# A change to a kernel

A Trainium2 kernel in raw Bass. Each change is traced through the code before it is run; then its result is given, and at the end why.

## The inputs

From the reference program:

~~~python
D_MODEL = 1024
BATCH = 1
SEQ = 1024
DEPTH = 2
DEC_BATCH = 1
DEC_SEQ = 64
PAST_LEN = 512
CHUNK = 64
QBLK = 128
N_A = DEPTH // 2
N_B = DEPTH - N_A
H_A = 8
DK_A = 64
DV_A = 2 * DK_A
QA = H_A * 2 * DK_A
H_B = 16
KV_B = 4
G_B = H_B // KV_B
DH_B = 64
D_FF = 2816
CONV_W = 3
PLE_DIM = 256
N_BUCKETS = 32
MAX_DIST = 128
EPS = 1e-6
NEG = -1e30
kernel_name = "yoco_diffattn_fox_stream_step"
_drawn_inputs = setup_inputs
def setup_inputs(seed: int = 0) -> dict:
    key = jax.random.key(seed)
    ks = jax.random.split(key, 32)
    def nrm(k, shape, scale):
        return jax.random.normal(k, shape, jnp.float32) * scale
    D = D_MODEL
    return {
        'x_prompt': nrm(ks[0], (BATCH, SEQ, D), 1.0),
        'x_sample': nrm(ks[1], (DEC_BATCH, DEC_SEQ, D), 1.0),
        'p_prompt': nrm(ks[2], (DEPTH, BATCH, SEQ, PLE_DIM), 1.0),
        'p_sample': nrm(ks[3], (DEPTH, DEC_BATCH, DEC_SEQ, PLE_DIM), 1.0),
        'cache_a_k': nrm(ks[4], (N_A, DEC_BATCH, H_A, PAST_LEN, 2 * DK_A), 1.0),
        'cache_a_v': nrm(ks[5], (N_A, DEC_BATCH, H_A, PAST_LEN, DV_A), 1.0),
        'cache_b_k': nrm(ks[6], (DEC_BATCH, KV_B, PAST_LEN, DH_B), 1.0),
        'cache_b_v': nrm(ks[7], (DEC_BATCH, KV_B, PAST_LEN, DH_B), 1.0),
        'cache_b_logf': jax.nn.log_sigmoid(nrm(ks[8], (DEC_BATCH, H_B, PAST_LEN), 1.0) + 2.0),
        'state_ffn_conv': nrm(ks[9], (DEPTH, DEC_BATCH, CONV_W - 1, 2 * D_FF), 1.0),
        'attn_norm': 1.0 + nrm(ks[10], (DEPTH, D), 0.01),
        'w_qkv_a': nrm(ks[11], (N_A, D, 3 * QA), D ** -0.5),
        'lambda_qk': nrm(ks[12], (N_A, 4, DK_A), 0.1),
        'subln_a': 1.0 + nrm(ks[13], (N_A, DV_A), 0.01),
        'w_o_a': nrm(ks[14], (N_A, H_A * DV_A, D), (H_A * DV_A) ** -0.5),
        'rel_bias': nrm(ks[15], (N_BUCKETS, H_A), 0.5),
        'kv_norm': 1.0 + nrm(ks[16], (D,), 0.01),
        'w_kvf_b': nrm(ks[17], (D, 2 * KV_B * DH_B + H_B), D ** -0.5),
        'b_f': 2.0 + nrm(ks[18], (H_B,), 0.1),
        'w_q_b': nrm(ks[19], (N_B, D, H_B * DH_B), D ** -0.5),
        'w_o_b': nrm(ks[20], (N_B, H_B * DH_B, D), (H_B * DH_B) ** -0.5),
        'ffn_norm': 1.0 + nrm(ks[21], (DEPTH, D), 0.01),
        'w_ffn_in': nrm(ks[22], (DEPTH, D, 2 * D_FF), D ** -0.5),
        'ffn_conv_w': nrm(ks[23], (DEPTH, CONV_W, 2 * D_FF), CONV_W ** -0.5),
        'ffn_conv_b': nrm(ks[24], (DEPTH, 2 * D_FF), 0.01),
        'w_ffn_out': nrm(ks[25], (DEPTH, D_FF, D), D_FF ** -0.5),
        'ple_norm': 1.0 + nrm(ks[26], (DEPTH, D), 0.01),
        'w_ple_gate': nrm(ks[27], (DEPTH, D, D), D ** -0.5),
        'w_ple_proj': nrm(ks[28], (DEPTH, PLE_DIM, D), PLE_DIM ** -0.5),
        'final_norm': 1.0 + nrm(ks[29], (D,), 0.01),
    }
def setup_inputs(seed=0):
    import zlib
    import numpy as np
    out = dict(_drawn_inputs(seed))
    spreads = {}
    factors = {'cache_b_logf': 28.199,
     'attn_norm': 4.536,
     'subln_a': 7.956,
     'kv_norm': 23.065,
     'ffn_norm': 5.054,
     'ffn_conv_b': 7.19,
     'ple_norm': 64.0,
     'final_norm': 34.438,
     'cache_a_k': 8.0,
     'cache_a_v': 8.0,
     'cache_b_k': 3.498,
     'cache_b_v': 5.118,
     'b_f': 3.295}
    for name, (base, spread) in spreads.items():
        noise = np.random.default_rng([zlib.crc32(name.encode()), seed]).standard_normal(out[name].shape)
        drawn = base * np.exp(spread * noise) if base else spread * noise
        out[name] = __import__('jax').numpy.asarray(drawn.astype(out[name].dtype))
    for name, factor in factors.items():
        out[name] = (out[name] * factor).astype(out[name].dtype)
    return out
~~~

## The kernel

This version passes the check below. Parts that the changes do not touch are left out, as marked.

~~~python
from contextlib import ExitStack
import numpy as np
import concourse.bass as bass
from concourse import mybir
F32 = mybir.dt.float32
F32R = mybir.dt.float32r
ALU = mybir.AluOpType
ACT = mybir.ActivationFunctionType
AX = mybir.AxisListType
P = 128
D = 1024
KT = D // P
TP, TS = 1024, 64
T = TP + TS
PAST = 512
DFF = 2816
NFF = DFF // P
NU = 2 * NFF
# ... lines 19 to 26 left out
NK = TP + PAST + TS
RELW = 384
CHUNK = 1024
A_CHUNKS, A_JOBS = 8, 6 * 2 + 2 * 11
F_GROUPS = NFF // 2
F_CHUNKS, F_JOBS = 4 + 2, 8 + 22
# ... lines 33 to 35 left out
def plan():
    at, c, g = {}, 0, 0
    for name, dc, dg in (
        ("A", 4 * A_CHUNKS, 4 * A_JOBS),
        ("F0", F_GROUPS * F_CHUNKS, F_GROUPS * F_JOBS),
# ... lines 41 to 43 left out
        ("F1", F_GROUPS * F_CHUNKS, F_GROUPS * F_JOBS),
        ("P1", P_CHUNKS, P_JOBS),
    ):
        at[name] = (c, g)
        c, g = c + dc, g + dg
    at["end"] = (c, g)
    return at
# ... lines 51 to 62 left out
ADDS = {"A": 0, "F0": 96, "B": 96 + 24 * F_GROUPS, "F1": 192 + 24 * F_GROUPS}
GS = {"A": group_starts("A"), "B": group_starts("B")}
# ... lines 65 to 72 left out
def program(nc, x_prompt, x_sample, p_prompt, p_sample, cache_a_k, cache_a_v, cache_b_k, cache_b_v,
# ... lines 74 to 77 left out
    at = plan()
    ctx = ExitStack()
    with ctx:
# ... lines 81 to 89 left out
        w_raw = [place(W0 + CHUNK * s, [P, CHUNK]) for s in range(2)]
        w_hi = [place(W0 + CHUNK * (2 + s), [P, CHUNK], F32R) for s in range(2)]
        w_lo = [place(W0 + CHUNK * (4 + s), [P, CHUNK], F32R) for s in range(2)]
        C0 = W0 + 6 * CHUNK
# ... lines 94 to 111 left out
        zero = small[:, 26:27]
# ... lines 113 to 155 left out
        bias_hi = place(PA + 7552 + T, [P, 256], F32R)
        bias_lo = place(PA + 7808 + T, [P, 256], F32R)
        osq = place(PA + 8064 + T, [P, P])
        END = PA + 8192 + T
        q_both = place(S0, [P, 2, T], F32R)
        q_pick = place(S0 + 2 * T, [P, 2, T], F32R)
        k_twice = place(S0 + 4 * T, [P, NK], F32R)
        k_gates = place(S0 + 6784, [P, NK], F32R)
        v_both = place(S0 + 6784 + NK, [P, 13, P], F32R)
        PB = S0 + 6784 + NK + 13 * P
        bT_hi = place(PB, [P, 2, 512], F32R)
        bT_lo = place(PB + 1024, [P, 2, 512], F32R)
        p_b = [[place(PB + 2048 + 2048 * s + 1024 * m, [P, 1024]) for m in range(2)] for s in range(2)]
        p_b.append([place(S0 + 4 * T + NK, [P, 768]), place(PB + 6144 + 2 * T, [P, 768])])
        vb_raw = place(PB + 4096, [P, 13, DHB])
        kdup = place(PB + 2048, [P, 13, P])
        o_rawb = place(PB + 6144, [P, 2, T])
        ff_hi = [place(S0 + 4 * T * b, [P, 2, T], F32R) for b in range(2)]
        ff_lo = [place(S0 + 4 * T * b + 2 * T, [P, 2, T], F32R) for b in range(2)]
        ubuf = [place(S0 + 8 * T + 1096 * s, [P, T + 4]) for s in range(2)]
        cg = place(S0 + 8 * T + 2192, [P, T + 2])
        cv = place(S0 + 8 * T + 2192 + 1096, [P, T + 2])
        sig = place(S0 + 8 * T + 2192 + 2192, [P, T + 2])
        ffr = place(S0 + 8 * T + 2192 + 2192, [P, T + 2])
        tail_rows = place(S0 + 8 * T, [88, 2, P])
        ptok = place(S0 + 4 * T, [P, 9, PLE])
        pj = place(S0 + 4 * T, [P, KT, T])
        gate = place(S0 + 12 * T, [P, 3, 384])
        kvtok = place(S0, [P, 4, 9, P])
        kvraw = [place(S0 + 4608 + T * s, [P, T]) for s in range(2)]
        F0 = S0 + 6784 + NK
        fb = [place(F0 + T * s, [16, T]) for s in range(6)]
        c_first = place(F0 + T, [16, NK], F32R)
        lcat = place(N0 + 2 * T, [16, PAST + TS])
        yb = place(H0, [P, KT, T])
        ytok = [place(S0 + 1024 * s, [P, D]) for s in range(4)]
        assert 4 * max(END, N0 + 4 * T, PB + 6144 + 2 * T + 768) + base <= nc.sbuf_usable_end, (
            4 * max(END, N0 + 4 * T) + base, nc.sbuf_usable_end)
        ps = ctx.enter_context(nc.psum_tensor("ps", [P, 8, 512], F32))
        psf = ps[:, :, :].rearrange("p a b -> p (a b)")
        rel_dram = nc.dram_tensor("rel_rows_dram", [P, 8, RELW], F32, kind="Internal")
        def sem(name):
            return ctx.enter_context(nc.semaphore(name))
        rows_loaded, consts_loaded = sem("rows_loaded"), sem("consts_loaded")
        rows_turned, rows_kept = sem("rows_turned"), sem("rows_kept")
        rel_widened, rel_made, rel_copied, rel_stored = sem("rel_widened"), sem("rel_made"), sem("rel_copied"), sem("rel_stored")
        setup_v, setup_a, setup_g = sem("setup_v"), sem("setup_a"), sem("setup_g")
# ... lines 203 to 209 stand in the diff
        q_high, qkv_kept = sem("q_high"), sem("qkv_kept")
        k_high, k_low, v_high, v_low = sem("k_high"), sem("k_low"), sem("v_high"), sem("v_low")
        side_loaded, side_high, side_low = sem("side_loaded"), sem("side_high"), sem("side_low")
        bias_masked = sem("bias_masked")
        k_stored, v_stored = sem("k_stored"), sem("v_stored")
        t_done, t_high, t_free = sem("t_done"), sem("t_high"), sem("t_free")
        s_done, max_done, exp_done = sem("s_done"), sem("max_done"), sem("exp_done")
        rz_done, ratio_done, diff_done = sem("rz_done"), sem("ratio_done"), sem("diff_done")
        pv_done, o_done, osq_done, orstd_done, on_done = sem("pv_done"), sem("o_done"), sem("osq_done"), sem("orstd_done"), sem("on_done")
        ot_done, ot_kept = sem("ot_done"), sem("ot_kept")
        act_high, act_low = sem("act_high"), sem("act_low")
        add_done = sem("add_done")
        u_kept, pad_set, conv_step, sig_done = sem("u_kept"), sem("pad_set"), sem("conv_step"), sem("sig_done")
        gated, ff_made, ff_high, ff_low = sem("gated"), sem("ff_made"), sem("ff_high"), sem("ff_low")
        tail_turned, tail_kept, conv_stored = sem("tail_turned"), sem("tail_kept"), sem("conv_stored")
        p_loaded, p_turned, p_high, p_low = sem("p_loaded"), sem("p_turned"), sem("p_high"), sem("p_low")
        pj_kept, gate_done, gated_pj = sem("pj_kept"), sem("gate_done"), sem("gated_pj")
        kvf_kept, kv_stored, lf_step_v, lf_step_a, lf_loaded, lf_stored = (
            sem("kvf_kept"), sem("kv_stored"), sem("lf_step_v"), sem("lf_step_a"), sem("lf_loaded"), sem("lf_stored"))
        tail_set, pad_done, ple_added = sem("tail_set"), sem("pad_done"), sem("ple_added")
        pick_made, gates_cleared, q_paired, picked = sem("pick_made"), sem("gates_cleared"), sem("q_paired"), sem("picked")
        scaled0, scaled1 = sem("scaled0"), sem("scaled1")
        o_half, o_first = sem("o_half"), sem("o_first")
        ln_done, oln_done = sem("ln_done"), sem("oln_done")
        c_high, c_low = sem("c_high"), sem("c_low")
        y_turned, y_kept_v, y_kept_a = sem("y_turned"), sem("y_kept_v"), sem("y_kept_a")
        y_stored = [sem(f"y_stored{s}") for s in range(4)]
        G_ATTN, G_FFN, G_PLE, G_KV, G_FIN = 0, 16, 32, 48, 56
        NORMS = [(G_ATTN, 1), (G_FFN, 1), (G_PLE, 1), (G_KV, 1), (G_ATTN + 8, 0), (G_FFN + 8, 1), (G_PLE + 8, 1),
                 (G_FIN, 1)]
        STATS = [sum(s for _, s in NORMS[:n]) for n in range(8)]
        def reg(i, per, const):
            return i * per + const
        def unit_counts(kind, i, u):
            if kind == "A":
                return dict(
                    first=isinstance(i, int) and u == 0, s=lambda k: reg(i, 36, 18 * u + k), n=lambda k: reg(i, 18, 9 * u + k),
                    T=lambda k: reg(i, 2 * T_A, T_A * u + 8 + k), H=lambda k: reg(i, 2 * H_A_, H_A_ * u + 2 + k),
                    V=lambda k: reg(i, 2 * NG["A"], NG["A"] * u + k))
            t0, h0, v0, nb = 8 * T_A + T_KVF, 8 * H_A_, 8 * NG["A"], NG["B"]
            return dict(
                first=False, b=lambda k: reg(i, 18, 9 * u + k), s=lambda k: reg(i, 36, 144 + 18 * u + k), n=lambda k: reg(i, 18, 72 + 9 * u + k),
                T=lambda k: reg(i, T_B, t0 + 4 + nb * u + k), H=lambda k: reg(i, T_B, h0 + 4 + nb * u + k),
                V=lambda k: reg(i, 2 * nb, v0 + nb * u + k))
        block = ctx.enter_context(nc.Block())
        @block.sync
        def _(sp):
            for src, r in ((attn_norm, G_ATTN), (ffn_norm, G_FFN), (ple_norm, G_PLE)):
# ... lines 258 to 267 left out
            def load_chunk(c, i, per, dst, src):
                if not (isinstance(i, int) and i == 0 and c < 2):
                    sp.wait_ge(w_split, reg(i, per, c - 1))
                sp.dma_start(dst, src).then_inc(w_loaded[c % 2], 16)
            def columns_chunk(c, i, per, w, n0, n=P):
                dst = w_raw[c % 2][:, :].rearrange("p (k n) -> p k n", n=P)[:, :, 0:n]
                load_chunk(c, i, per, dst, w.rearrange("(k p) n -> p k n", p=P)[:, :, bass.ds(n0, n)])
            def rows_chunk(c, i, per, w, r0, half):
                dst = w_raw[c % 2][:, :].rearrange("p (k n) -> p k n", n=512)
                src = w.rearrange("(k p) n -> p k n", p=P)[:, bass.ds(r0, 2), 512 * half:512 * half + 512]
                load_chunk(c, i, per, dst, src)
# ... lines 279 to 283 left out
                    rows_chunk(6 + half, i, A_CHUNKS, w_o_a[0], reg(i, 2, 0), half)
            mixer_a(0)
            with sp.Fori(1, 4) as i:
                mixer_a(i)
            def ffn(l):
                c0 = at[f"F{l}"][0]
                def up(c, i, j):
                    for kt in range(2):
                        for half in range(2):
                            columns_chunk(c + 2 * kt + half, i, 12, w_ffn_in[l],
                                          reg(i, 256 * j[0], 256 * j[1] + 128 * kt + DFF * half))
                def down(c, i, j):
                    for half in range(2):
                        rows_chunk(c + half, i, 12, w_ffn_out[l], reg(i, 2 * j[0], 2 * j[1]), half)
                up(c0, 0, (0, 0))
                with sp.Fori(0, 5) as i:
                    up(c0 + 4, i, (2, 1))
                    down(c0 + 8, i, (2, 0))
                    up(c0 + 10, i, (2, 2))
                    down(c0 + 14, i, (2, 1))
                down(c0 + 64, 0, (0, 10))
            def ple(l):
                c0 = at[f"P{l}"][0]
                for half in range(2):
                    rows_chunk(c0 + half, 0, 0, w_ple_proj[l], 0, half)
                with sp.Fori(0, 4) as i:
                    for u in range(2):
                        columns_chunk(c0 + 2 + u, i, 2, w_ple_gate[l], reg(i, 256, 128 * u))
            ffn(0)
            ple(0)
            c0 = at["K"][0]
            columns_chunk(c0, 0, 0, w_kvf_b, 512, 16)
            for n in range(4):
                columns_chunk(c0 + 1 + n, 0, 0, w_kvf_b, 128 * n)
            c0 = at["B"][0]
            with sp.Fori(0, 4) as i:
                for u in range(2):
                    columns_chunk(c0 + u, i, B_CHUNKS, w_q_b[0], reg(i, 256, 128 * u))
                for half in range(2):
                    rows_chunk(c0 + 2 + half, i, B_CHUNKS, w_o_b[0], reg(i, 2, 0), half)
            ffn(1)
            ple(1)
        @block.gpsimd
        def _(pool):
            pool.memset(mean_w, 1.0 / D).then_inc(setup_g, 1)
            pool.memset(zero, 0.0).then_inc(setup_g, 1)
            pool.memset(eps_col, EPS * DVA).then_inc(setup_g, 1)
# ... lines 331 to 352 stand in the diff
                pe.matmul(out, a_hi, b_hi, start=start, stop=False, skip_group_check=True)
                pe.matmul(out, a_hi, b_lo, start=False, stop=False, skip_group_check=True)
                return pe.matmul(out, a_lo, b_hi, start=False, stop=stop, skip_group_check=True)
            def column_jobs(c, i, per, before=None, first_h=None, segments=(0, 1, 2)):
                slot = c % 2
                if 0 in segments:
                    pe.wait_ge(w_split, reg(i, per, c + 1))
                for s in segments:
                    a, n = SEGS[s]
                    if before is not None:
                        before(s)
                    for k in range(KT):
                        if first_h is not None:
                            pe.wait_ge(hl_done, first_h + KT * s + k + 1)
                        m = three(ps[:, s, 0:n], w_hi[slot][:, 128 * k:128 * k + 128],
                                  w_lo[slot][:, 128 * k:128 * k + 128], h_hi[:, k, a:a + n], h_lo[:, k, a:a + n],
                                  k == 0, k == KT - 1)
                    m.then_inc(gemm_done if s < 2 else chunk_done, 1)
            def row_jobs(c, i, per, hi, lo, freed, jobs_before, always=False, ready=None):
                for half in range(2):
                    slot = (c + half) % 2
                    pe.wait_ge(w_split, reg(i, per, c + half + 1))
                    for n in range(4):
                        for s, (a, w) in enumerate(SEGS):
                            j = 12 * half + 3 * n + s
                            if j >= 4 or always:
                                pe.wait_ge(freed, jobs_before(j - 3))
                            if ready is not None and j < 3:
                                ready(s)
                            out = ps[:, 4 + j % 4, 0:w]
                            for k in range(2):
                                cc = 512 * k + 128 * n
                                m = three(out, w_hi[slot][:, cc:cc + 128], w_lo[slot][:, cc:cc + 128],
                                          hi[:, k, a:a + w], lo[:, k, a:a + w], k == 0, k == 1)
                            m.then_inc(gemm_done if j % 12 < 11 else chunk_done, 1)
            def norm(n):
                if not NORMS[n][1]:
                    return
                pe.wait_ge(acc_done, 7 * (STATS[n] + 1))
                for s, (a, w) in enumerate(SEGS):
                    pe.matmul(ps[:, s, 0:w], mean_w[:, :], acc[:, a:a + w], start=True, stop=True).then_inc(mean_done, 1)
            pe.wait_ge(ident_loaded, 16)
            for b in range(9):
                rows = P if b < 8 else TS
                pe.wait_ge(tok_loaded[b % 4], 16 * (b // 4 + 1))
                for half in range(2):
                    g = 2 * b + half
# ... lines 400 to 428 left out
            def scores_a(t, m, uc):
# ... lines 430 to 439 left out
                for c0, c1, kh, kl, kc in pieces:
# ... lines 441 to 444 left out
                    first = max(0, width - (256 if t < 8 else 192))
                    b0, b1 = max(c0, first), c1
                    if b0 < b1:
                        o = 256 - width
                        for part in (bias_hi, bias_lo):
                            last = pe.matmul(psf[:, s0 + b0:s0 + b1], ident_r[:, :], part[:, b0 + o:b1 + o],
                                             start=False, stop=part is bias_lo, skip_group_check=True)
                last.then_inc(s_done, 1)
            def next_queries(uc, following, t):
                if following is not None and 9 <= t <= 11:
                    c, i, per = following
                    column_jobs(c, i, per, lambda s: pe.wait_ge(exp_done, uc["s"](17 if s < 2 else 18)),
                                segments=(t - 9,))
            def attention_a(uc, following):
                def values(t, g):
                    k = GS["A"][t] + g
                    if g == 0 and (t or not uc["first"]):
# ... lines 462 to 464 left out
                    for b, (_, vi, r) in enumerate(groups[g]):
                        v = vc[r:P, vi - 9] if vi >= 9 else v_a[r:P, vi]
                        for part in (aT_hi, aT_lo):
                            mm = pe.matmul(ps[:, 6, 0:256], part[r:P, k % 2, 128 * b:128 * b + 128],
                                           v.rearrange("p a d -> p (a d)"), start=g == 0 and b == 0 and part is aT_hi,
                                           stop=g == len(groups) - 1 and b == len(groups[g]) - 1 and part is aT_lo,
# ... lines 471 to 492 left out
            def turn_output(t, uc):
                pe.wait_ge(on_done, uc["n"](t + 1))
                if t or not uc["first"]:
                    pe.wait_ge(ot_kept, uc["n"](t))
                pe.transpose(ps[:, 7, 0:P], otok[t % 2][:, :], ident[:, :]).then_inc(ot_done, 1)
            def scores_b(t, m, uc):
# ... lines 499 to 502 left out
                width, first = (128 * (t + 1), 0) if t < 8 else (PAST + TS, TP)
                for c0 in range(0, width, 512):
                    c1 = min(c0 + 512, width)
                    out = psf[:, 1024 * m + c0:1024 * m + c1]
                    pe.matmul(out, q_both[:, m, a:b], k_twice[:, first + c0:first + c1], start=True, stop=False,
                              skip_group_check=True)
                    pe.matmul(out, q_pick[:, m, a:b], k_gates[:, first + c0:first + c1], start=False, stop=c1 < width,
# ... lines 510 to 513 left out
            def attention_b(uc, following):
                def values(t, g):
# ... lines 516 to 520 left out
                    for b, (_, vi, r) in enumerate(groups[g]):
                        for part in (bT_hi, bT_lo):
                            mm = pe.matmul(ps[:, 6 + t % 2, 0:256], v_both[r:P, vi, :],
                                           part[r:P, k % 2, 256 * b:256 * b + 256],
                                           start=g == 0 and b == 0 and part is bT_hi,
                                           stop=g == len(groups) - 1 and b == len(groups[g]) - 1 and part is bT_lo,
# ... lines 527 to 553 left out
            def pair_a(i, first):
                for u in range(2):
# ... lines 556 to 562 left out
                    if u == 0:
                        column_jobs(0, i, A_CHUNKS, None, 0 if first else None)
                    if u == 0 and not first:
# ... lines 566 to 571 left out
                    pe.wait_ge(w_split, reg(i, A_CHUNKS, c + 1))
                    for s, (a, n) in enumerate(SEGS):
                        bank_free(2)(s)
                        for k in range(KT):
                            m = three(ps[:, s, 0:n], w_hi[c % 2][:, 128 * k:128 * k + 128],
                                      w_lo[c % 2][:, 128 * k:128 * k + 128], h_hi[:, k, a:a + n], h_lo[:, k, a:a + n],
                                      k == 0, k == KT - 1)
                        m.then_inc(gemm_done if s < 2 else chunk_done, 1)
# ... lines 580 to 595 left out
            with pe.Fori(1, 4) as i:
                pair_a(i, False)
            def ffn(l):
                c0 = at[f"F{l}"][0]
                u0, a0 = 3 * NU * l, ADDS[f"F{l}"]
                norm(1 if l == 0 else 5)
                def up(c, i, j, first=False):
                    for q in range(4):
                        def before(s, q=q):
                            if not (first and q == 0):
                                pe.wait_ge(u_kept, reg(i, 12 * j[0], u0 + 12 * j[1] + 3 * q + s - 2))
                        column_jobs(c + q, i, 12, before, 24 * (1 if l == 0 else 5) if (first and q == 0) else None)
                def down(c, i, j, buf):
                    pe.wait_ge(ff_low, reg(i, 2 * j[0], 2 * F_GROUPS * l + 2 * j[1] + 2))
# ... lines 610 to 612 left out
                with pe.Fori(0, 5) as i:
# ... lines 614 to 622 left out
            def ple(l):
                c0 = at[f"P{l}"][0]
# ... lines 625 to 627 left out
                pe.wait_ge(add_done, ADDS[f"F{l}"] + 24 * F_GROUPS)
# ... lines 629 to 642 left out
                with pe.Fori(0, 3) as i:
                    for q in range(2):
                        column_jobs(c0 + 4 + q, i, 2, lambda s, q=q: pe.wait_ge(gate_done, reg(i, 6, 24 * l + 3 * q + s + 4)))
            ffn(0)
            ple(0)
            norm(3)
            c0, _ = at["K"]
# ... lines 650 to 656 left out
            cb = at["B"][0]
            def group_b(i, first):
                tb = 8 * T_A + T_KVF
                for u in range(2):
# ... lines 661 to 665 left out
                    if u == 0:
                        if first:
# ... lines 668 to 672 left out
                        if not first:
# ... lines 674 to 676 left out
                        if not first:
# ... lines 678 to 680 left out
                        if first:
# ... lines 682 to 689 left out
            with pe.Fori(1, 4) as i:
                group_b(i, False)
            ffn(1)
# ... lines 693 to 705 left out
        def _(act):
            def wait_column_job(c, g, i, per_c, per_g, s):
                if s < 2:
                    act.wait_ge(gemm_done, reg(i, per_g, g + s + 1))
                else:
                    act.wait_ge(chunk_done, reg(i, per_c, c + 1))
# ... lines 712 to 728 left out
            def high_step(n, j):
                a, w = SEGS[j // KT]
                act.wait_ge(hn_done, 24 * n + j + 1)
                act.activation(h_hi[:, j % KT, a:a + w], hn[j % 5][:, 0:w], ACT.Copy).then_inc(hh_done, 1)
            def norm_high(n, h_free=None):
                if h_free is not None:
                    act.wait_ge(chunk_done, h_free)
# ... lines 736 to 756 left out
            act.activation(ident_r, ident, ACT.Copy).then_inc(setup_a, 1)
            act.activation(causal_r, causal_in, ACT.Copy).then_inc(setup_a, 1)
            act.wait_ge(x_kept, 18)
            for k in range(KT):
                square(0, k)
                act.wait_ge(rel_made, k + 1)
                act.activation(rel_rows[:, k, :], ps[:, 4 + k % 4, 0:RELW], ACT.Copy).then_inc(rel_copied, 1)
# ... lines 764 to 769 left out
            def high(kind, t, g, uc, th):
                k, per = GS[kind][t] + g, 128 if kind == "A" else 256
                n = per * len(groups_of(kind, t)[g])
# ... lines 773 to 775 left out
                act.activation(th[:, k % 2, 0:n], ps[:, 4 + k % 2, 0:n], ACT.Copy).then_inc(t_high, 1)
# ... lines 777 to 786 left out
            def queries_high_a(u, s, i):
                a, n = SEGS[s]
                wait_column_job(3 * u, 6 * u, i, A_CHUNKS, A_JOBS, s)
                act.activation(q_hi[:, a:a + n], ps[:, s, 0:n], ACT.Copy, scale=0.125).then_inc(q_high, 1)
            def attention_a(uc):
                for t in range(13):
# ... lines 793 to 812 left out
                    for g in range(len(groups_of("A", u)) if 0 <= u <= 8 else 0):
                        high("A", u, g, uc, aT_hi)
# ... lines 815 to 822 left out
            def queries_high(u, s, i):
                a, n = SEGS[s]
                c, g = at["B"]
                wait_column_job(c + u, g + 2 * u, i, B_CHUNKS, B_JOBS, s)
                for m in range(2):
                    q = act.activation(q_both[0:64, m, a:a + n], ps[64 * m:64 * m + 64, s, 0:n], ACT.Copy, scale=0.125)
                q.then_inc(q_high, 1)
                act.wait_ge(q_high, reg(i, 6, 24 + 3 * u + s + 1))
                act.activation(q_pick[0:64, :, a:a + n], q_both[0:64, :, a:a + n].bitcast(F32), ACT.Copy)\
                   .then_inc(q_paired, 1)
            def attention_b(uc):
                def output(u):
# ... lines 835 to 837 left out
                    for m in range(2):
                        o = act.activation(o_rawb[64 * m:64 * m + 64, uc["tile"], a:b],
                                           ps[0:64, 6 + u % 2, 128 * m + skip:128 * m + 128], ACT.Copy)
                    o.then_inc(o_half, 1)
                for t in range(12):
                    u, v = t - 2, t - 3
                    groups = len(groups_of("B", u)) if 0 <= u <= 8 else 0
                    if groups:
                        high("B", u, 0, uc, bT_hi)
                    if t <= 8:
                        exponentials(t, 0, uc, p_b[t % 3][0])
                    if groups > 1:
                        high("B", u, 1, uc, bT_hi)
                    if 1 <= v <= 7:
                        output(v)
                    if 1 <= t <= 9:
# ... lines 854 to 858 left out
                        act.activation(probs, probs, ACT.Copy, scale=rz[:, c:c + 1]).then_inc(scaled1, 1)
                    if t <= 8:
                        exponentials(t, 1, uc, p_b[t % 3][1])
                    for g in range(2, groups):
                        high("B", u, g, uc, bT_hi)
                    if uc["tile"] == 0 and t >= 10:
                        queries_high(1, t - 10, uc["i"])
                    if uc["tile"] == 1 and t >= 10:
                        outputs_high(t - 10, uc, o_rawb)
                    if v in (0, 8):
                        output(v)
                if uc["tile"] == 0:
                    queries_high(1, 2, uc["i"])
                else:
                    outputs_high(2, uc, o_rawb)
            def outputs_high(s, uc, src):
                a, n = SEGS[s]
                act.wait_ge(uc["made"], uc["n"](3 * s + 3))
                for k in range(2):
                    act.activation(act_hi[:, k, a:a + n], src[:, k, a:a + n], ACT.Copy).then_inc(act_high, 1)
            act.wait_ge(hl_done, 24)
            act.wait_ge(rel_stored, 16)
            act.preload_act_table_set("natural_log_exp_and_others")
            with act.Fori(0, 4) as i:
                for u in range(2):
                    uc = unit_counts("A", i, u)
                    uc["k_stored"] = reg(i, 64, 32 * u + 32)
                    uc["v"] = reg(i, 2, u + 1)
                    head = reg(i, 2, u)
                    if u == 0:
                        load_sides(head)
                        for s in range(3):
                            queries_high_a(0, s, i)
                    uc["i"] = i
                    for g in range(2):
                        act.wait_ge(t_done, uc["T"](g + 1 - 8))
                        act.activation(kc_hi[:, 256 * g:256 * g + 256], ps[:, 4 + g, 0:256], ACT.Copy).then_inc(t_high, 1)
                    act.wait_ge(bias_masked, reg(i, 2, u + 1))
                    act.activation(bias_hi, bias_raw, ACT.Copy).then_inc(side_high, 1)
                    act.activation(vc[:, :, 0, :], vc_raw, ACT.Copy).then_inc(side_high, 1)
                    for s, (a, n) in enumerate(SEGS):
                        act.wait_ge(qkv_kept, reg(i, 18, 9 * u + 3 + s + 1))
                        act.activation(k_hi[:, a:a + n], raw[:, a:a + n], ACT.Copy).then_inc(k_high, 1)
                    act.wait_ge(t_free, uc["T"](5 - 8))
                    for dram, rows, blk in ((a_k_p, (0, P), slice(0, 8)), (a_k_s, (64, P), slice(8, 9))):
                        act.dma_start(head_rows(dram[0, 0], head, blk), ktok[rows[0]:rows[1], blk, :]).then_inc(k_stored, 16)
                    act.wait_ge(t_free, uc["T"](0))
                    act.activation(v_a[:, :, 0, :], vtok, ACT.Copy).then_inc(v_high, 1)
                    for dram, rows, blk in ((a_v_p, (0, P), slice(0, 8)), (a_v_s, (64, P), slice(8, 9))):
                        act.dma_start(head_rows(dram[0, 0], head, blk), vtok[rows[0]:rows[1], blk, :]).then_inc(v_stored, 16)
                    uc["tile"], uc["made"] = u, ot_kept
                    attention_a(uc)
            def ffn(l):
                c0, g0 = at[f"F{l}"]
                u0, f0 = NU * l, NFF * l
# ... lines 914 to 921 stand in the diff
                            if s == 0 and not (first and q < 2 and l == 0):
                                act.wait_ge(conv_step, reg(i, 12 * j[0], 3 * (unit - 1)))
                            wait_column_job(c + q, g + 2 * q, i, 12, 60, s)
                            if s < 2:
                                a, n = SEGS[s]
                                act.activation(ub[:, 2 + a:2 + a + n], ps[:, s, 0:n], ACT.Copy).then_inc(u_kept, 1)
                            else:
                                if q % 2 == 0 and not (first and q == 0):
                                    tile = f0 + 2 * j[1] + q // 2 - 1
                                    high(i, 2 * j[0], tile, buf if q == 2 else 1 - buf, 1 if q == 0 else 0)
                                if q % 2 == 1:
                                    act.wait_ge(conv_step, reg(i, 12 * j[0], 3 * (unit - 1) + 3))
                                    if not (first and q == 1):
                                        act.wait_ge(ff_low, reg(i, 2 * j[0], f0 + 2 * j[1] + q // 2))
                                    act.activation(sig, cg, ACT.Sigmoid).then_inc(sig_done, 1)
                                act.activation(ub[:, 2 + 768:2 + 1024], ps[:, 2, 0:256], ACT.Copy)
                                act.activation(ub[:, 1028:1028 + TS], ps[:, 2, 256:320], ACT.Copy).then_inc(u_kept, 1)
# ... lines 939 to 945 stand in the diff
                act.wait_ge(chunk_done, c0 - 2)
                act.dma_start(ptok[:, 0:8, :], p_prompt[l, 0].rearrange("(b p) d -> p b d", p=P)).then_inc(p_loaded, 16)
                act.dma_start(ptok[0:TS, 8, :], p_sample[l, 0]).then_inc(p_loaded, 16)
                squares(n, add_done, ADDS[f"F{l}"] + 24 * (F_GROUPS - 1), 3)
                for r, dram in enumerate((conv_p, conv_s)):
                    act.wait_ge(tail_kept, 2 * l + r + 1)
                    act.dma_start(dram[l, 0].rearrange("r (n p) -> (r n) p", p=P), tail_rows[:, r, :]).then_inc(conv_stored, 16)
                for k in range(2):
                    for s, (a, w) in enumerate(SEGS):
                        act.wait_ge(p_turned, 6 * l + 3 * k + s + 1)
                        act.activation(act_hi[:, k, a:a + w], ps[:, 3 * k + s, 0:w], ACT.Copy).then_inc(p_high, 1)
                act.wait_ge(conv_stored, 32 * (l + 1))
                for s in range(3):
                    root(n, s)
                for j in range(24):
                    half = j // 12
                    if j % 12 < 11:
                        act.wait_ge(gemm_done, g0 + 11 * half + j % 12 + 1)
                    else:
                        act.wait_ge(chunk_done, c0 + half + 1)
                    a, w = SEGS[j % 3]
                    act.activation(pj[:, j // 3, a:a + w], ps[:, 4 + j % 4, 0:w], ACT.Copy).then_inc(pj_kept, 1)
                    high_step(n, j)
                for k in range(KT):
                    for s, (a, w) in enumerate(SEGS):
                        wait_column_job(c0 + 2 + k, g0 + 22 + 2 * k, 0, 0, 0, s)
                        if k:
                            act.wait_ge(gated_pj, 24 * l + 3 * k + s - 2)
                        act.activation(gate[:, s, 0:w], ps[:, s, 0:w], ACT.Sigmoid).then_inc(gate_done, 1)
                    if k:
                        act.wait_ge(ple_added, 24 * l + 3 * k)
                        square(n + 1, k - 1)
                act.wait_ge(ple_added, 24 * l + 24)
                square(n + 1, KT - 1)
            act.wait_ge(v_stored, 8 * 32)
            squares(1, add_done, 72, 3)
            norm_high(1)
            ffn(0)
            ple(0, 2)
            norm_high(3)
            act.dma_start(lcat[:, 0:PAST], cache_b_logf[0]).then_inc(lf_loaded, 16)
            act.wait_ge(lf_step_v, 1)
            act.activation(fb[2], fb[1], ACT.Exp, scale=-1.0).then_inc(lf_step_a, 1)
            act.wait_ge(lf_step_v, 2)
            act.activation(fb[4], fb[3], ACT.Ln).then_inc(lf_step_a, 1)
            def store_kv(n):
                act.wait_ge(t_free, 8 * T_A + 3 * n + 3)
# ... lines 993 to 1005 left out
            for dst in (c_first, k_gates[64:80, :]):
                act.activation(dst[:, 0:TP], fb[0][:, 0:TP], ACT.Copy, scale=-1.0).then_inc(c_high, 1)
                act.activation(dst[:, TP:NK], fb[3][:, 0:PAST + TS], ACT.Copy, scale=-1.0).then_inc(c_high, 1)
            store_kv(2)
            store_kv(3)
            norm_high(4, at["K"][0] + 5)
# ... lines 1012 to 1015 left out
            cb, gb = at["B"]
            with act.Fori(0, 4) as i:
# ... lines 1018 to 1025 left out
                for u in range(2):
# ... lines 1027 to 1029 left out
                    if u == 0:
                        act.wait_ge(side_loaded, reg(i, 144, 8 * 48 + 144))
                        for rows, blk in VB_PARTS:
                            v = act.activation(v_both[rows, blk, 0:64], vb_raw[rows, blk, :], ACT.Copy)
                        v.then_inc(side_high, 1)
                        for g, (k0, n) in enumerate(K_GROUPS):
                            act.wait_ge(t_done, uc["T"](g + 1 - 4))
                            act.activation(k_twice[:, k0:k0 + n], ps[:, 4 + g % 2, 0:n], ACT.Copy).then_inc(t_high, 1)
# ... lines 1038 to 1042 left out
            ffn(1)
# ... lines 1044 to 1046 left out
            for b in range(9):
# ... lines 1048 to 1050 left out
                act.activation(ytok[b % 4][:, 512:1024], ps[:, 4 + (2 * b + 1) % 4, :], ACT.Copy).then_inc(y_kept_a, 1)
# ... lines 1052 to 1060 left out
        def _(dve):
            def wait_column_job(c, g, i, per_c, per_g, s):
                if s < 2:
                    dve.wait_ge(gemm_done, reg(i, per_g, g + s + 1))
                else:
                    dve.wait_ge(chunk_done, reg(i, per_c, c + 1))
            def add_rows(c, g, i, per_c, per_g, between=None):
                for j in range(24):
# ... lines 1069 to 1071 left out
                    else:
                        dve.wait_ge(chunk_done, reg(i, per_c, c + half + 1))
                    a, w = SEGS[j % 3]
                    xs = x[:, j // 3, a:a + w]
                    dve.tensor_tensor(xs, xs, ps[:, 4 + j % 4, 0:w], ALU.add).then_inc(add_done, 1)
                    if between is not None:
                        between(j)
            def add_squares(n, k):
# ... lines 1080 to 1083 left out
                dve.tensor_tensor(acc, acc, sq[k % 2], ALU.add).then_inc(acc_done, 1)
# ... lines 1085 to 1121 left out
            dve.tensor_copy(rel_wide, rel_in.unsqueeze(2).broadcast_to([32, 8, P])).then_inc(rel_widened, 1)
# ... lines 1123 to 1132 left out
            dve.tensor_reduce(lsum, lam_prod.rearrange("p (a d) -> p a d", a=2), AX.X, ALU.add).then_inc(setup_v, 1)
# ... lines 1134 to 1142 left out
            def low(kind, t, g, uc, th, tl):
                k, per = GS[kind][t] + g, 128 if kind == "A" else 256
                n = per * len(groups_of(kind, t)[g])
# ... lines 1146 to 1159 left out
            def attention_a(uc, tile):
                def difference(t):
# ... lines 1162 to 1170 left out
                    dve.scalar_tensor_tensor(probs[:, 0, 0:n], probs[:, 1, 0:n], ratio[:, t % 2:t % 2 + 1],
                                             probs[:, 0, 0:n], ALU.mult, ALU.add).then_inc(diff_done, 1)
                for t in range(13):
# ... lines 1174 to 1193 left out
                    if 0 <= u <= 8:
# ... lines 1195 to 1199 left out
                        dve.tensor_tensor(otok[u % 2], otok[u % 2], ps[:, 6, P:256], ALU.add).then_inc(o_done, 1)
# ... lines 1201 to 1204 left out
            def pick_heads(h):
                for m in range(2):
                    p = dve.tensor_copy(q_pick[64:P, m, :], pick[64:P, bass.ds(h + m, 1)].broadcast_to([64, T]))
# ... lines 1208 to 1215 left out
            def attention_b(uc, tile):
                def output(u):
# ... lines 1218 to 1220 left out
                    for m in range(2):
                        o = o_rawb[64 * m:64 * m + 64, tile, a:b]
                        last = dve.tensor_tensor(o, o, ps[64:128, 6 + u % 2, 128 * m + skip:128 * m + 128], ALU.add)
# ... lines 1224 to 1258 left out
            def outputs_low(s, uc, src):
                a, n = SEGS[s]
                for k in range(2):
                    dve.wait_ge(act_high, uc["high"](2 * s + k + 1))
                    dve.tensor_tensor(act_lo[:, k, a:a + n], src[:, k, a:a + n], act_hi[:, k, a:a + n].bitcast(F32),
                                      ALU.subtract).then_inc(act_low, 1)
            def pair_a(i, between=None):
                for u in range(2):
# ... lines 1267 to 1302 left out
                    uc["high"], uc["i"] = lambda k: reg(i, 6, k), i
# ... lines 1304 to 1306 left out
            with dve.Fori(0, 3) as i:
# ... lines 1308 to 1311 left out
            def ffn(l):
                c0, g0 = at[f"F{l}"]
                u0, f0 = NU * l, NFF * l
# ... lines 1315 to 1317 left out
                def low(i, per, tile, buf, kt):
                    dve.wait_ge(ff_high, reg(i, per, tile + 1))
                    dve.tensor_tensor(ff_lo[buf][:, kt, :], ffr[:, 0:T], ff_hi[buf][:, kt, :].bitcast(F32),
                                      ALU.subtract).then_inc(ff_low, 1)
                def filter_step(q, i, j, step):
# ... lines 1323 to 1334 left out
                    elif step == 1:
                        dve.wait_ge(pad_done, reg(i, 4 * j[0], unit + 1))
                        dve.tensor_scalar(dst, ub[:, 2:T + 4], col(88), col(132), ALU.mult, ALU.add).then_inc(conv_step, 1)
                    elif step == 2:
                        dve.wait_ge(conv_step, reg(i, 12 * j[0], 3 * unit + 1))
                        dve.scalar_tensor_tensor(dst, ub[:, 1:T + 3], col(44), dst, ALU.mult, ALU.add).then_inc(conv_step, 1)
                    else:
                        dve.wait_ge(conv_step, reg(i, 12 * j[0], 3 * unit + 2))
                        dve.scalar_tensor_tensor(dst, ub[:, 0:T + 2], col(0), dst, ALU.mult, ALU.add).then_inc(conv_step, 1)
                def gate_step(q, i, j, step):
                    tile = f0 + 2 * j[1] + q // 2
# ... lines 1346 to 1354 left out
                def up(i, j, buf, tiles, first=False):
                    for q in range(tiles):
                        filter_step(q, i, j, 0)
                        if q % 2 == 0 and not (first and q == 0):
                            low(i, 2 * j[0], f0 + 2 * j[1] + q // 2 - 1, buf if q == 2 else 1 - buf, 1 if q == 0 else 0)
# ... lines 1360 to 1372 left out
                with dve.Fori(0, 5) as i:
# ... lines 1374 to 1377 left out
                low(0, 0, f0 + NFF - 1, 0, 1)
# ... lines 1379 to 1383 left out
            def ple(l, n):
                c0, g0 = at[f"P{l}"]
# ... lines 1386 to 1393 left out
                def sums(i, first=False):
                    for q in range(2):
                        for s, (a, w) in enumerate(SEGS):
# ... lines 1397 to 1402 left out
                            dve.tensor_tensor(xn, xn, pn, ALU.add).then_inc(ple_added, 1)
                        if not first:
                            dve.wait_ge(sq_done, reg(i, 2, 8 * st + q))
                            dve.wait_ge(acc_done, reg(i, 2, 7 * st + q - 2))
                            dve.tensor_tensor(acc, acc, sq[(q + 1) % 2], ALU.add).then_inc(acc_done, 1)
                sums(0, True)
                with dve.Fori(1, 4) as i:
                    sums(i)
                add_squares(n + 1, KT - 1)
            ffn(0)
            ple(0, 2)
            normalise(3)
            ck, gk = at["K"]
            for s, (a, w) in enumerate(SEGS):
                wait_column_job(ck, gk, 0, 0, 0, s)
                dve.tensor_scalar(fb[0][:, a:a + w], ps[0:16, s, 0:w], bf_col, None, ALU.add).then_inc(kvf_kept, 1)
# ... lines 1419 to 1433 left out
            dve.tensor_scalar(fb[3], fb[2], 1.0, None, ALU.add).then_inc(lf_step_v, 1)
# ... lines 1435 to 1437 left out
            dve.scalar_tensor_tensor(fb[5], fb[1], 0.0, fb[1], ALU.is_equal, ALU.add).then_inc(lf_step_v, 1)
# ... lines 1439 to 1449 left out
            dve.tensor_tensor(fb[5], fb[5], fb[1], ALU.add).then_inc(lf_step_v, 1)
# ... lines 1451 to 1457 left out
            dve.tensor_tensor_scan(fb[0][:, 0:TP], one[0:16].broadcast_to([16, TP]), fb[5][:, 0:TP], 0.0, ALU.mult,
                                   ALU.add).then_inc(lf_step_v, 1)
            dve.tensor_tensor_scan(fb[3][:, 0:PAST + TS], one[0:16].broadcast_to([16, PAST + TS]), lcat, 0.0, ALU.mult,
                                   ALU.add).then_inc(lf_step_v, 1)
# ... lines 1462 to 1471 left out
            dve.tensor_tensor(pick, ident[:, 64:80], ident[:, 96:112], ALU.add).then_inc(pick_made, 1)
            dve.wait_ge(pick_made, 1)
            dve.wait_ge(kv_stored, 256)
            cb, gb = at["B"]
            def group_b(i, between=None):
                for u in range(2):
                    uc = unit_counts("B", i, u)
                    uc["picks"], uc["high"] = reg(i, 4, 2), lambda k: reg(i, 6, 24 + k)
# ... lines 1480 to 1496 left out
            with dve.Fori(0, 3) as i:
# ... lines 1498 to 1501 left out
            ffn(1)
# ... lines 1503 to 1526 left out
def shape_constants():
    rel = np.arange(RELW) - 255
    n = np.abs(rel)
    large = 8 + sum((n * n >= (64 << j)).astype(np.int64) for j in range(1, 8))
# ... lines 1531 to 1550 left out
~~~

## The check

Each version is built for the chip and then run in the instruction-level simulator with its race detector on. The run must end, and the outputs must be finite and agree with the reference within bounds. A version can fail by a data race, a semaphore race, a deadlock, NaN or inf, wrong values, a read of memory that it has not written, or a refusal by the build. The simulator fills memory that was never written with NaN and refuses most reads of bytes that still belong to an earlier tile. The race detector takes semaphore waits and drains, with what follows from them, as order. Queue order serves between TensorE's matmuls and transposes, except in the row-tile case below; on another engine it does not order a compute instruction's write after an earlier compute instruction's read, whatever the distance. It also counts as data races, when nothing orders them, two engines on one PSUM bank and 32-partition quadrant, reads included; two matmuls from different row tiles of one tiling mode into one bank and quadrant; and two Pool instructions in which different Q7 cores both read or both write the same 16 partitions, the cores being counted from each operand's start partition. A wait on an engine's compute instruction covers its earlier compute instructions. Most reads of SBUF or PSUM bytes last written under another tensor's name are refused, padding included.

## Change 1, to the kernel above

~~~diff
--- before.py
+++ after.py
@@ -203,7 +203,7 @@
         ident_loaded, tok_loaded = sem("ident_loaded"), [sem(f"tok_loaded{s}") for s in range(4)]
         x_turned, x_kept = sem("x_turned"), sem("x_kept")
         w_loaded = [sem("w_loaded0"), sem("w_loaded1")]
-        w_high, w_split = sem("w_high"), sem("w_split")
+        w_high, w_high_act, w_split = sem("w_high"), sem("w_high_act"), sem("w_split")
         gemm_done, chunk_done = sem("gemm_done"), sem("chunk_done")
         sq_done, acc_done, mean_done, rstd_done = sem("sq_done"), sem("acc_done"), sem("mean_done"), sem("rstd_done")
         hn_done, hh_done, hl_done = sem("hn_done"), sem("hh_done"), sem("hl_done")
@@ -331,22 +331,34 @@
             pool.memset(eps_mean, EPS).then_inc(setup_g, 1)
             pool.memset(one, 1.0).then_inc(setup_g, 1)
             pool.wait_ge(setup_g, 5)
-            def split(slot, loads, before, c):
-                pool.wait_ge(w_loaded[slot], loads)
-                if before is not None:
-                    pool.wait_ge(chunk_done, before)
-                pool.tensor_tensor(w_hi[slot], w_raw[slot], zero.broadcast_to([P, CHUNK]), ALU.add).then_inc(w_high, 1)
-                pool.wait_ge(w_high, c)
+            f0, f1, f_chunks = at["F0"][0], at["F1"][0], F_GROUPS * F_CHUNKS
+            def split(c, i=0, per=0, ffn=None):
+                slot = c % 2
+                if ffn is None:
+                    by_act = sum(f_chunks - 1 for f in (f0, f1) if c > f)
+                    pool.wait_ge(w_loaded[slot], reg(i, 8 * per, 16 * (c // 2 + 1)))
+                    if c >= 2:
+                        pool.wait_ge(chunk_done, reg(i, per, c - 1))
+                    pool.tensor_tensor(w_hi[slot], w_raw[slot], zero.broadcast_to([P, CHUNK]), ALU.add).then_inc(w_high, 1)
+                    pool.wait_ge(w_high, reg(i, per, c + 1 - by_act))
+                else:
+                    pool.wait_ge(w_high_act, reg(i, per, (f_chunks - 1) * ffn + c - (f0, f1)[ffn]))
                 pool.tensor_tensor(w_lo[slot][:, :], w_raw[slot][:, :], w_hi[slot][:, :].bitcast(F32),
                                    ALU.subtract).then_inc(w_split, 1)
-            split(0, 16, None, 1)
-            split(1, 16, None, 2)
-            split(0, 32, 1, 3)
-            total = at["end"][0]
-            assert (total - 3) % 2 == 0
-            with pool.Fori(0, (total - 3) // 2) as i:
-                split(1, i * 16 + 32, i * 2 + 2, i * 2 + 4)
-                split(0, i * 16 + 48, i * 2 + 3, i * 2 + 5)
+            def splits(first, end, ffn=None):
+                pairs = (end - first) // 2
+                with pool.Fori(0, pairs) as i:
+                    split(first, i, 2, ffn)
+                    split(first + 1, i, 2, ffn)
+                if (end - first) % 2:
+                    split(end - 1, ffn=ffn)
+            split(0)
+            split(1)
+            splits(2, f0 + 1)
+            splits(f0 + 1, f0 + f_chunks, 0)
+            splits(f0 + f_chunks, f1 + 1)
+            splits(f1 + 1, f1 + f_chunks, 1)
+            splits(f1 + f_chunks, at["end"][0])
         @block.tensor
         def _(pe):
             def three(out, a_hi, a_lo, b_hi, b_lo, start, stop):
@@ -914,8 +926,14 @@
                 def high(i, per, tile, buf, kt):
                     act.wait_ge(ff_made, reg(i, per, tile + 1))
                     act.activation(ff_hi[buf][:, kt, :], ffr[:, 0:T], ACT.Copy).then_inc(ff_high, 1)
+                def weights_high(c, i):
+                    slot = c % 2
+                    act.wait_ge(w_loaded[slot], reg(i, 96, 16 * (c // 2 + 1)))
+                    act.wait_ge(chunk_done, reg(i, 12, c - 1))
+                    act.activation(w_hi[slot], w_raw[slot], ACT.Copy).then_inc(w_high_act, 1)
                 def up(c, g, i, j, buf, first=False):
                     for q in range(4):
+                        weights_high(c + q + 1, i)
                         unit = u0 + 4 * j[1] + q
                         ub = ubuf[q % 2]
                         for s in range(3):
@@ -939,7 +957,12 @@
                 up(c0, g0, 0, (0, 0), 0, True)
                 with act.Fori(0, 5) as i:
                     up(c0 + 4, g0 + 8, i, (2, 1), 1)
+                    weights_high(c0 + 9, i)
+                    weights_high(c0 + 10, i)
                     up(c0 + 10, g0 + 38, i, (2, 2), 0)
+                    weights_high(c0 + 15, i)
+                    weights_high(c0 + 16, i)
+                weights_high(c0 + 65, 0)
                 high(0, 0, f0 + NFF - 1, 0, 1)
             def ple(l, n):
                 c0, g0 = at[f"P{l}"]
~~~

### Trace

1. Hunks, in order.
 - Semaphores: `w_high_act` is added beside `w_high` and `w_split`.
 - Pool: `split` is now keyed by chunk `c`. With `ffn` set it drops the waits on `w_loaded` and `chunk_done` and the `w_hi` write, and waits on `w_high_act`. `splits` walks ranges of chunks.
 - ACT `ffn`: `weights_high(c, i)` writes `w_hi[c % 2]` from `w_raw[c % 2]`. It is called in `up` ahead of each unit.
 - ACT `ffn` loop: `weights_high` for c0+9, c0+10, c0+15, c0+16, then c0+65 after the loop.
 No tile, bank or shape changes.

2. Chunk numbers. A has 4*8 = 32, so f0 = 32. F has 11*6 = 66, so F0 is 32..97. The old bound loads give P0 2+8 = 10 (98..107), K 5 (108..112) and B 4*4 = 16 (113..128). Hence f1 = 129, F1 is 129..194, P1 is 195..204 and the end is 205. The old assert agrees: 205-3 = 202 is even. The constants of `plan` for P, K and B are left out; these come from the loader's calls.

3. Pool coverage. `split(0)` and `split(1)` come first. `splits(2, 33)` has 15 pairs, 2..31, then `split(32)`. `splits(33, 98, 0)` has 32 pairs, 33..96, then 97. `splits(98, 130)` has 16 pairs, 98..129. `splits(130, 195, 1)` has 32 pairs, 130..193, then 194. `splits(195, 205)` has 5 pairs, 195..204. All 205 chunks appear once, in order, so `w_split` still equals c+1 after chunk c, as PE and the loader need. A step of 2 keeps the slot `c % 2` fixed within each loop body.

4. Pool's wait values. For c = 3 the old loop waited for loads 32, `chunk_done` 2 and `w_high` 4. The new code gives 16*(1+1) = 32, 2 and 4, and the load count advances by 8*2 = 16 per trip. Is `by_act` right after F0? Pool has made 33 `w_high` increments (0..32), so chunk 98 makes the 34th; the wait is 98+1-65 = 34. Chunk 129 has `c > f1` false: 130-65 = 65 = 33+32. Chunk 195 waits for 196-130 = 66, its own increment. Chunk 204 waits for 75, the last one. These match exactly, so each wait covers Pool's own `w_hi` write before the subtract reads it.

5. ACT coverage. `up(c0, ...)` makes c0+1..c0+4. At i = 0, `up(c0+4)` makes c0+5..c0+8, then c0+9 and c0+10, then `up(c0+10)` makes c0+11..c0+14, then c0+15 and c0+16. That is 12 per trip. At i = 2 the trip makes c0+29..c0+40; at i = 4 it makes c0+53..c0+64. Then c0+65 follows. The total is 65 in chunk order, with no gap. Pool waits for c-32 in F0 (33 gives 1, 97 gives 65) and 65+c-129 in F1 (130 gives 66, 194 gives 130). Chunk c's own increment is the one waited for.

6. ACT's wait values. The load wait advances 96 = 6 loads of 16 per slot per 12 chunks, and `chunk_done` advances 12. For c = 33 these are 16*17 = 272 on slot 1 and 32. Slot 1 has had chunks 1, 3, ..., 33, which is 17 loads. Can a later load fill the count? The load of c+2 waits for `w_split` at c+1, which follows ACT's copy of c through `w_high_act`. Only one load per slot is in flight, which also meets the DMA warning about shared semaphores.

7. Does ACT overwrite `w_hi[slot]` while it is still read? Its readers for chunk c-2 are PE and Pool's subtract. `chunk_done` at c-1 means chunks 0..c-2 are finished on PE. PE began c-2 only after `w_split` at c-1, so Pool's read is behind it too. Closed.

8. Pool lost its wait on `chunk_done` before writing `w_lo[slot]`. Is PE's read of c-2 still ordered? ACT waited for c-1 before its copy, the copy raises `w_high_act`, and Pool waits for that. What follows from waits counts, so the write is ordered. The same chain carries the landing of the DMA into `w_raw` to Pool's read. In the other direction, the loader's overwrite waits for `w_split`, after both ACT's and Pool's reads.

9. Handover. Pool writes `w_hi[0]` for 32, while ACT's first write, 33, uses slot 1, last used by 31; `chunk_done` 32 covers it. Pool resumes at 98, slot 0, with `chunk_done` 97, which covers PE on ACT's chunk 96. At F1, Pool makes 129 (slot 1), and ACT's 130 waits for 129, so chunk 128 is done. Closed.

10. Can ACT block on itself in the up chunks? `weights_high(c+q+1)` waits for `chunk_done` at c+q, so chunk c+q-1 is finished. For q ≥ 1, ACT already saw that chunk's s = 2 job. The load it awaits needs chunk c+q-1 split, for which ACT's share came two calls earlier. Neither wait needs the copies of unit c+q that follow. For c0+1 every earlier phase has ended, and PE's chunk c0 is not required.

11. The down chunks. `weights_high(c0+10)` waits for c0+9, so chunk c0+8, the first half of a row job, must finish. PE needs `ff_low` at 2 for tiles 0 and 1. ACT calls `high` for tile 1 in `up(c0+4)` at q = 0, s = 2, already issued. PE's job 11 also needs additions through j = 8-1. Could DVE, interleaving steps with `between`, want something ACT has yet to make? Steps on group 1 need `u_kept` and `sig_done`, both issued inside `up(c0+4)`. Steps on c0+10's columns need PE to pass the down jobs first: ACT's base g0+38 = 8+8+22 counts both down halves before those columns. Such a dependence would have stopped the old version as well. DVE's call lines are left out, but PE's order bounds them.

12. The next call, c0+11, waits for c0+10, so chunk c0+9 is done. PE's job 23 needs additions through j = 19, again before the c0+10 columns. ACT's `high` for tile 3 comes later and is needed by `down(c0+14)`, at `ff_low` 4. Before c0+16, ACT has passed that `high` in `up(c0+10)` q = 0. No cycle appears.

13. The tail is the tightest place. `weights_high(c0+65)` stands before `high` of tile 21. It waits for c0+64, so chunks up to c0+63, the down of group 9, needing `ff_low` at 20. Chunk c0+64, which needs tile 21, is not awaited. DVE's `low` for tile 21 is placed after its loop. Had `chunk_done` c0+65 been awaited here, a cycle would exist; the value is c-1 = c0+64, so it closes.

14. Operands. ACT reads fp32 SBUF and writes an F32R tile with `ACT.Copy`, the form of `act_hi`; ScalarE may read and write SBUF, and computes in fp32. The Trainium skill's page on activation LUTs says copy is in every table set, so Sigmoid beside it is safe. Pool then takes the residue from whichever high part was written, so `w_hi + w_lo` keeps the value. One more semaphore leaves the named list below the 256 on the core, of which some are reserved.

15. Weighing. Counts, slots and transitive orders all close. The riskiest new accesses are Pool's `w_lo` write with no wait of its own on PE, closed by `act.wait_ge(chunk_done, reg(i, 12, c - 1))` ahead of `w_high_act`, and ACT's blocking waits before the down chunks, closed by PE's job order. What remains is the unseen DVE interleaving. The forecast is that the version passes.

Verdict before the run: it passes the check (chance of passing: 88 in 100).

### Result

The version passed the check. It also gave the right result on a Trainium2 chip.

## Why change 1 passed

A near version failed with a semaphore race:

~~~text
SemaphoreRace: Activation (I-12121) increments semaphore 120:w_high from 33 to 34 and is not ordered after Pool (I-678)'s wait for it >= 33, which can be met by Pool (I-676) (incremented it to 33) and also by this update: on hardware the wait may pass after either.
~~~

From that version to this one:

~~~diff
--- before.py
+++ after.py
@@ -204,5 +204,5 @@
         x_turned, x_kept = sem("x_turned"), sem("x_kept")
         w_loaded = [sem("w_loaded0"), sem("w_loaded1")]
-        w_high, w_split = sem("w_high"), sem("w_split")
+        w_high, w_high_act, w_split = sem("w_high"), sem("w_high_act"), sem("w_split")
         gemm_done, chunk_done = sem("gemm_done"), sem("chunk_done")
         sq_done, acc_done, mean_done, rstd_done = sem("sq_done"), sem("acc_done"), sem("mean_done"), sem("rstd_done")
@@ -332,28 +332,31 @@
             pool.memset(one, 1.0).then_inc(setup_g, 1)
             pool.wait_ge(setup_g, 5)
-            def split(c, i=0, per=0, high=True):
+            f0, f1, f_chunks = at["F0"][0], at["F1"][0], F_GROUPS * F_CHUNKS
+            def split(c, i=0, per=0, ffn=None):
                 slot = c % 2
-                if high:
+                if ffn is None:
+                    by_act = sum(f_chunks - 1 for f in (f0, f1) if c > f)
                     pool.wait_ge(w_loaded[slot], reg(i, 8 * per, 16 * (c // 2 + 1)))
                     if c >= 2:
                         pool.wait_ge(chunk_done, reg(i, per, c - 1))
                     pool.tensor_tensor(w_hi[slot], w_raw[slot], zero.broadcast_to([P, CHUNK]), ALU.add).then_inc(w_high, 1)
-                pool.wait_ge(w_high, reg(i, per, c + 1))
+                    pool.wait_ge(w_high, reg(i, per, c + 1 - by_act))
+                else:
+                    pool.wait_ge(w_high_act, reg(i, per, (f_chunks - 1) * ffn + c - (f0, f1)[ffn]))
                 pool.tensor_tensor(w_lo[slot][:, :], w_raw[slot][:, :], w_hi[slot][:, :].bitcast(F32),
                                    ALU.subtract).then_inc(w_split, 1)
-            def splits(first, end, high=True):
+            def splits(first, end, ffn=None):
                 pairs = (end - first) // 2
                 with pool.Fori(0, pairs) as i:
-                    split(first, i, 2, high)
-                    split(first + 1, i, 2, high)
+                    split(first, i, 2, ffn)
+                    split(first + 1, i, 2, ffn)
                 if (end - first) % 2:
-                    split(end - 1, high=high)
-            f0, f1, f_chunks = at["F0"][0], at["F1"][0], F_GROUPS * F_CHUNKS
+                    split(end - 1, ffn=ffn)
             split(0)
             split(1)
             splits(2, f0 + 1)
-            splits(f0 + 1, f0 + f_chunks, False)
+            splits(f0 + 1, f0 + f_chunks, 0)
             splits(f0 + f_chunks, f1 + 1)
-            splits(f1 + 1, f1 + f_chunks, False)
+            splits(f1 + 1, f1 + f_chunks, 1)
             splits(f1 + f_chunks, at["end"][0])
         @block.tensor
@@ -928,5 +931,5 @@
                     act.wait_ge(w_loaded[slot], reg(i, 96, 16 * (c // 2 + 1)))
                     act.wait_ge(chunk_done, reg(i, 12, c - 1))
-                    act.activation(w_hi[slot], w_raw[slot], ACT.Copy).then_inc(w_high, 1)
+                    act.activation(w_hi[slot], w_raw[slot], ACT.Copy).then_inc(w_high_act, 1)
                 def up(c, g, i, j, buf, first=False):
                     for q in range(4):
~~~

The easiest break is at the handover from Pool to ACT. ACT's `weights_high` for chunk 33 waits only for `w_loaded[1]` at 272 and `chunk_done` at 32. That load waits for `w_split` at 32, which is chunk 31. Nothing in it follows Pool's work on chunk 32.

In the near version both engines raised `w_high`. Pool's wait for chunk 32 was `reg(i, per, c + 1)` = 33, meant for its own write of `w_hi[0]`. ACT's increment for chunk 33 could come first and meet that wait. The message says this: ACT's I-12121 takes `w_high` from 33 to 34, unordered after Pool's I-678, which waits for 33 and is meant to be met by I-676.

Here ACT ends in `.then_inc(w_high_act, 1)`, so each semaphore has one incrementing engine. Pool's own wait becomes `c + 1 - by_act`: 33 at chunk 32, 34 at 98, 65 at 129, 66 at 195. In the FFN ranges Pool waits for 1 to 65, then 66 to 130, on `w_high_act`. The rule for a `>=` wait is that an increment which the wait does not count, but which could also meet it, must be ordered after the wait or after the increments it counts; ACT's was ordered after neither.

The trace in hindsight. The forecast was right. Steps 4 and 5 decided it: the counts on `w_high` and `w_high_act` each match one engine's increments, and a recount gives the same values. The trace did not ask whether ACT at chunk 33 may run ahead of Pool at chunk 32, which is why this version has two semaphores; step 9 looked only at slot reuse there. Steps 11 to 13 on deadlock rested partly on left-out DVE and PE lines; the passing run settles them, and the reported chip run gave the right result. Step 2 inferred the P, K and B sizes from the loader's calls, and the pass agrees with them.

To carry over. When part of one engine's work moves to a second engine, check whether the second engine's increment can arrive before the increments that the first engine's wait on the same semaphore counts; if so, give each engine its own semaphore and recount the waits at every handover.
